# A change to a kernel

A Trainium2 kernel in raw Bass. Each change is traced through the code before it is run; then its result is given, and at the end why.

## The inputs

From the reference program:

~~~python
D_MODEL = 1024
BATCH = 1
SEQ = 1024
DEPTH = 2
HEAD_DIM = 64
POOL_WIDTH = D_MODEL // 4
POOL_WINDOWS = (2, 4, 8, 16)
N_POOL_GROUPS = len(POOL_WINDOWS)
POOL_GC = POOL_WIDTH // N_POOL_GROUPS
ATTN_WIDTH = D_MODEL - POOL_WIDTH
N_ATTN_HEADS = ATTN_WIDTH // HEAD_DIM
DIL_PATTERNS = ((128, 1), (512, 4), (2048, 16))
HEADS_PER_PATTERN = N_ATTN_HEADS // len(DIL_PATTERNS)
ROT_DIM = HEAD_DIM // 4
ROPE_THETA = 500000.0
BLK = 128
D_FF = 4 * D_MODEL
PLE_DIM = 256
EPS = 1e-6
DEPTH_2 = 1
ATT_HEAD_DIM = 64
D_ATT = D_MODEL // 2
N_ATT_HEADS = D_ATT // ATT_HEAD_DIM
D_CONV = D_MODEL // 2
N_CONV_GROUPS = 8
CONV_WIDTH = 31
Q_BLOCK = 128
LN_EPS = 1e-5
GATE_INIT_STD = 0.02
DEEPNORM_ALPHA = (2 * DEPTH_2) ** 0.25
DEEPNORM_BETA = (8 * DEPTH_2) ** -0.25
IN_WIDTHS = (D_ATT, D_ATT, D_ATT, D_ATT, D_CONV, D_CONV, D_CONV, D_MODEL, D_MODEL)
D_IN = sum(IN_WIDTHS)
_first_inputs = second_inputs
_narrow_inputs = second_inputs
_drawn_inputs = setup_inputs
def setup_inputs(seed=0):
    out = dict(first_inputs(seed))
    for name, value in second_inputs(seed + 1).items():
        if name != "x":
            out[name + "_2"] = value
    return out
def setup_inputs(seed=0):
    import zlib
    import numpy as np
    out = dict(_drawn_inputs(seed))
    spreads = {}
    factors = {'norm1': 4.762,
     'pool_scale': 5.034,
     'norm3': 200.0,
     'norm2': 8.0,
     'p': 4.289,
     'w_gate': 6.149,
     'w_ple': 4.282}
    for name, (base, spread) in spreads.items():
        noise = np.random.default_rng([zlib.crc32(name.encode()), seed]).standard_normal(out[name].shape)
        drawn = base * np.exp(spread * noise) if base else spread * noise
        out[name] = __import__('jax').numpy.asarray(drawn.astype(out[name].dtype))
    for name, factor in factors.items():
        out[name] = (out[name] * factor).astype(out[name].dtype)
    return out
~~~

## The kernel

This version passes the check below. Parts that the changes do not touch are left out, as marked.

~~~python
import math
import numpy as np
import concourse.bass as bass
from concourse import mybir
F32 = mybir.dt.float32
F32R = mybir.dt.float32r
I32 = mybir.dt.int32
ALU = mybir.AluOpType
ACT = mybir.ActivationFunctionType
P = 128
KC = 8
S = 1024
HALF = 512
# ... lines 14 to 19 left out
DEPTH = 2
PART_A, PART_B, FFN, GATE, PANELS = 20, 28, 36, 100, 108
BLOCKS, UP = 8, 4
UNITS = 6
GROUPS = 3
# ... lines 25 to 32 left out
def half_no(l, n, hf, ple=0):
# ... lines 34 to 37 left out
    else:
        assert n >= GATE
        m = GATE_AT + 4 * (n - GATE) + 2 * hf + ple
    return l * HALVES + m
def half_bank_no(no):
# ... lines 43 to 49 stand in the diff
        return None
    return max((n for n in range(max(no - 10, 0), no) if half_bank_no(n) == half_bank_no(no)), default=None)
def panel_end(g):
    l, n = divmod(g, PANELS)
# ... lines 54 to 58 left out
LAST = BLOCKS - 1
# ... lines 60 to 66 left out
def prods_before(l, n):
    b, r = divmod(n - FFN, 2 * UP)
# ... lines 69 to 74 left out
def use_drained(l, use):
    b, i = divmod(use, 24)
    if i < 2 * UP:
        return TAKEN * l + 32 * b + i + 1
    j, k = divmod(i - 2 * UP, 4)
# ... lines 80 to 90 left out
    return (len(table) * LAST + (LAST_HIDS if table in (HID_LOWS, HID_HIGHS) else 0)) * l
def hid_no(table, l, b, x, i):
    return hid_before(table, l) + len(table) * b + table.index((x, i))
# ... lines 94 to 102 stand in the diff
        at.setdefault(m, []).append((k, job))
    def put_a(u, *job):
        put(2 * PART_A + u // len(CHUNKS_A), u % len(CHUNKS_A), *job)
    put(3, 4, "stat", 0)
    put(5, 4, "stat", 1)
    for hf in range(2):
        put(UP_AT[hf], 7, "stat2", hf)
        put(GATE_AT + 2 * hf, 7, "stat3", hf)
        for c in range(2):
            put(late_at(1 + 2 * hf, c), 2, "turn_p", c, hf)
    for unit in range(UNITS - 1):
# ... lines 114 to 121 stand in the diff
    put(28, 3, "stat_in", 0)
    put(29, 4, "shares", 0)
    for hf in range(2):
        put(30 + 2 * hf, 0, "turn_w", 0, hf)
        put(30 + 2 * hf, 4, "spread", 0, hf, 0)
        put(31 + 2 * hf, 0, "spread", 0, hf, 1)
# ... lines 128 to 135 stand in the diff
        put_a(45 + 10 * hf, "turn_w", 1, hf)
        for g in range(GROUPS):
            put_a(48 + 10 * hf + 2 * g, "spread", 1, hf, g)
    for m in at:
        at[m].sort(key=lambda x: x[0])
# ... lines 141 to 166 left out
    at = HN3_ORDER.index((i, hf)) if kind == Y_HN3 else 2 * i + hf
    return Y_FIRST + l * (Y_ALL - 64) + (kind if kind == Y_HN2 else kind - 64) + at
def y_no(l, kind, i, hf):
    at = HN3_ORDER.index((i, hf)) if kind == Y_HN3 else 2 * i + hf
# ... lines 171 to 184 left out
ROUNDS = [(qb, part, min(HALF, P * (qb + 1) - HALF * part)) for qb in range(8) for part in range(1 + qb // 4)]
TURN_LAG, MEET_LAG = 2, 3
STEPS2 = len(ROUNDS) + MEET_LAG
def weave2():
    at = {}
    def put(m, k, *job):
        at.setdefault(m, []).append((k, job))
    put(0, 1, "stat", 0)
    put(1, 3, "stat", 1)
    for c in range(PAIRS):
        m0 = 2 * QKV + 6 * (c + 1)
# ... lines 196 to 202 left out
        at[m].sort(key=lambda x: x[0])
# ... lines 204 to 217 left out
def in_pattern(x, g):
    if g == 1:
        return x.rearrange("p (n i r) -> p r n i", n=2, i=128, r=4)
    if g == 2:
        return x.rearrange("p (i r) -> p r i", i=64, r=16)
    return x
# ... lines 224 to 235 left out
def has_prev(g, j):
    return (g == 0 and j > 0) or (g == 1 and j % 2 == 1)
def two_blocks(nc, x, p, positions, norm1, w_in, pool_w, pool_scale, w_out, norm2, w_up, w_down,
# ... lines 239 to 242 left out
    SCALE = 64 ** -0.5
# ... lines 244 to 246 left out
    def place(name, shape, dt=F32, at=None):
        size = 4 * int(np.prod(shape[1:]))
        offset = cursor[0] if at is None else at
        if at is None:
            cursor[0] += -(-size // 32) * 32
        return nc.alloc_sbuf_tensor_at(name, shape, dt, offset=offset)
    TILE = 4 * S
# ... lines 254 to 269 left out
    at_ple = cursor[0]
# ... lines 271 to 273 left out
    at_tmp = cursor[0]
# ... lines 275 to 278 left out
    ident = place("ident", [P, P])
# ... lines 280 to 283 left out
    gains = place("gains", [P, DEPTH, 3, KC])
    pool_gain = place("pool_gain", [P, DEPTH, 2])
# ... lines 286 to 294 left out
    assert cursor[0] <= nc.sbuf_usable_end, (cursor[0], nc.sbuf_usable_end)
    rope_c = place("rope_c", [P, S], at=at_h)
    rope_s = place("rope_s", [P, S], at=at_h + TILE)
    q_t = [place(f"q_t{i}", [P, S], at=at_h + (2 + 3 * i) * TILE) for i in range(2)]
    k_t = [place(f"k_t{i}", [P, S], at=at_h + (3 + 3 * i) * TILE) for i in range(2)]
    v_t = [place(f"v_t{i}", [P, 8, P], at=at_h + (4 + 3 * i) * TILE) for i in range(2)]
# ... lines 301 to 305 left out
    attn = [place("attn0", [P, 3, S], at=at_Q + 4 * TILE), place("attn1", [P, 3, S], at=at_Q + 10 * TILE)]
    shared_hi = [place("shared_hi0", [P, 3, S], F32R, at=at_Q + 7 * TILE), place("shared_hi1", [P, 3, S], F32R, at=at_P)]
    shared_lo = [place("shared_lo0", [P, 3, S], F32R, at=at_Q + 4 * TILE), place("shared_lo1", [P, 3, S], F32R, at=at_P + 3 * TILE)]
    swapped_rows = place("swapped_rows", [P, S], at=at_Q + 13 * TILE)
# ... lines 310 to 316 stand in the diff
    sel = place("sel", [P, GROUPS, P], F32R, at=at_spare + 512)
    row_stat = place("row_stat", [P, UNITS, 8, 4], at=at_spare + 2048)
    read_back = place("read_back", [P, 8, GROUPS, 4], at=at_spare + 2816)
    neg_max = place("neg_max", [P, 2, 2], at=at_spare + 3200)
    top = place("top", [P, 8, 2], at=at_spare + 3232)
    share = place("share", [P, 8, GROUPS, 2], at=at_spare + 3296)
    shared_sum = place("shared_sum", [P, 8, GROUPS, 2], at=at_spare + 3488)
    total = place("total", [P, 8, 2], at=at_spare + 3680)
    weights = place("weights", [P, 8, GROUPS, 2], at=at_spare + 3744)
# ... lines 326 to 336 left out
    p1_copy = place("p1_copy", [P, HALF], at=at_ple + 1024)
# ... lines 338 to 344 left out
    at_rope = at_ple
# ... lines 346 to 354 left out
    assert at_rstd + 4 * TILE <= at_spare + 4096
# ... lines 356 to 364 left out
    at_early = (at_rstd, at_rstd + 2048, at_ple, at_ple + 2048, at_ple + 4096, at_ple + 6144, at_ple + 8192, at_mask)
# ... lines 366 to 373 left out
    y_out = place("y_out", [P, 8, D], at=at_Q + 8 * TILE)
    stat_sum = place("stat_sum", [P, S], at=at_rope)
    ln_mean = place("ln_mean", [P, S], at=at_rope + TILE)
# ... lines 377 to 383 stand in the diff
    y_banks = bank[4:8] + bank[0:4]
    ffn_banks = bank[6:8] + bank[0:3]
    h_d = nc.dram_tensor("h_scratch", (DEPTH, KC, P, S), F32, kind="Internal").ap()
    stats_d = nc.dram_tensor("stats_scratch", (DEPTH, 2, S, GROUPS, 4), F32, kind="Internal").ap()
# ... lines 388 to 403 left out
    stats_out = sem("stats_out")
# ... lines 405 to 432 left out
    side_done = sem("side_done")
    scored = sem("scored")
    probs_turned = sem("probs_turned")
    attended = sem("attended")
# ... lines 437 to 447 left out
    exped = sem("exped")
    probs_taken = sem("probs_taken")
    attn_taken = sem("attn_taken")
# ... lines 451 to 461 left out
    masked = sem("masked")
    max_ready = sem("max_ready")
# ... lines 464 to 474 left out
    rows_empty = sem("rows_empty")
# ... lines 476 to 576 left out
    def step_no(l, unit, s):
        return (l * UNITS + unit) * STEPS + s
# ... lines 579 to 583 left out
    def _(sp):
        def load(g):
# ... lines 586 to 588 left out
            if g < ALL:
                l, n = divmod(g, PANELS)
                cols = slice((n - PART_A) % 8 * P, (n - PART_A) % 8 * P + P)
                if n < PART_A:
                    c, group = (n - 2) // 3 // GROUPS, (n - 2) // 3 % GROUPS
                    at = n if n < 2 else 2 + 6 * ((n - 2) % 3) + 2 * group + c
                    src = w_in_d[l][:, :, at * P:at * P + P]
# ... lines 596 to 599 left out
                elif n < FFN:
                    src = w_out_d[l][:, 3:8:2, cols]
                elif n < GATE:
# ... lines 603 to 608 left out
                    src = w_up_d[l][:, :, f:f + P]
                else:
                    src = w_gate_d[l][:, :, (n - GATE) * P:(n - GATE) * P + P]
            else:
                m = g - ALL
                if m < QKV:
                    src, f = w_in2_d, 16 + m // 2 + 4 * (m % 2)
                elif m < Z_ATT:
                    src, f = w_in2_d, (m - QKV) // 3 + 4 * ((m - QKV) % 3)
                elif m < G_ATT:
                    src, f = w_in2_d, 12 + m - Z_ATT
                elif m < Z_CONV:
                    src, f = (w_ap_d, (m - G_ATT) // 2) if m % 2 else (w_in2_d, 28 + (m - G_ATT) // 2)
                elif m < G_CONV:
                    src, f = w_in2_d, 24 + m - Z_CONV
                elif m < W_OUT2:
                    src, f = (w_cp_d, (m - G_CONV) // 2) if m % 2 else (w_in2_d, 36 + (m - G_CONV) // 2)
# ... lines 626 to 630 left out
                src = src[:, :, f * P:(f + 1) * P]
# ... lines 632 to 727 left out
        for dst, src in ((ln_gain, ln_g_2), (ln_shift, ln_b_2)):
# ... lines 729 to 737 left out
    def _(pool):
# ... lines 739 to 769 left out
        def split_pair(n):
            slot, nth, buf, raw = n % 2, pair_no(n), pair_no(n) % 2, pair_raw(n)
# ... lines 772 to 808 left out
        def window(dst, src, w, part=slice(0, P)):
# ... lines 810 to 846 left out
        def attention_consts(l):
# ... lines 848 to 855 left out
            blocks = sel_made[:].rearrange("p g (e m) -> p g e m", e=2)
# ... lines 857 to 912 left out
        pool.wait_ge(exped, DEPTH * UNITS * STEPS * 2)
# ... lines 914 to 960 left out
        def add_x(c):
# ... lines 962 to 965 left out
            for hf in range(2):
                cols = half_cols(hf)
                dst = x_early[c][hf][:] if c < 4 else x_late[:, c - 4, cols]
                g.tensor_tensor(dst, Q_hi[:, c, cols].bitcast(F32), Q_lo[:, c, cols].bitcast(F32), ALU.add).then_inc(x_added, 1)
# ... lines 970 to 984 left out
    def _(pe):
# ... lines 986 to 990 left out
        def operand(l, n, k, hf):
            cols = half_cols(hf)
            if n < PART_A:
                hi, lo, at, first = P_hi[:, k, cols], P_lo[:, k, cols], hn1_no(l, k, hf), n == 0
            elif n < PART_B:
# ... lines 996 to 1001 left out
                first = n == PART_A
            elif n < FFN:
                hi, lo, at, first = shared_hi[1][:, k, cols], shared_lo[1][:, k, cols], source_no(l, SHARED1, k, hf), n == PART_B
            elif n < GATE:
                hi, lo, at, first = Q_hi[:, k, cols], Q_lo[:, k, cols], source_no(l, HN2, k, hf), n == FFN
            else:
                hi, lo, at, first = Q_hi[:, k, cols], Q_lo[:, k, cols], source_no(l, HN3, k, hf), n == GATE
            if first:
# ... lines 1010 to 1029 left out
        def sum_features(l, hf, squares_summed, *job):
            side_starts(l, *job)
            pe.wait_ge(summed, squares_summed)
            t.matmul(side, ones[:], sumsq[:, half_cols(hf)], start=True, stop=True).then_inc(side_done, 1)
        def turn_v(l, unit, b):
            side_starts(l, "turn_v", unit, b)
            pe.wait_ge(half_free, half_no(l, 4 + 3 * unit, 1) + 1)
# ... lines 1037 to 1087 stand in the diff
            pe.wait_ge(pool_bd_loaded, 64 * (l + 1))
            t.matmul(side, pool_bd[:, c], pool_u[:, c, half_cols(hf)], start=True, stop=True).then_inc(side_done, 1)
        def turn_w(l, c, hf):
            side_starts(l, "turn_w", c, hf)
            pe.wait_ge(share_step, 8 * (2 * l + c) + 8)
            for j in range(4):
                mm = t.transpose(side[0:6, j * P:j * P + P], weights[:, 4 * hf + j].rearrange("p g e -> p (g e)"), ident[:])
            mm.then_inc(side_done, 1)
        def spread(l, c, hf, g):
            side_starts(l, "spread", c, hf, g)
# ... lines 1098 to 1104 stand in the diff
            for b in range(4):
                mm = t.transpose(side[:, b * P:b * P + P], p_raw[:, b, c * P:c * P + P], ident[:])
            mm.then_inc(side_done, 1)
        def woven(l, m, k):
            for at, job in WEAVE.get(m, ()):
# ... lines 1110 to 1116 left out
                elif kind == "stat3":
                    sum_features(l, args[0], max(sum_no(l, Y_HN3, i, args[0]) for i in range(KC)) + 1, *job)
# ... lines 1119 to 1125 stand in the diff
                    turn_w(l, *args)
                elif kind == "spread":
                    spread(l, *args)
                elif kind == "turn_p":
                    turn_p(l, *args)
        def turn_x(i):
            hf, k = divmod(i, KC)
# ... lines 1133 to 1135 left out
            for b in range(4):
                mm = t.transpose(x_banks[i % 2][:, b * P:b * P + P], x_raw[:, 4 * hf + b, k * P:k * P + P], ident[:])
            mm.then_inc(x_turned, 1)
        def half_starts(no):
            l, m = divmod(no, HALVES)
            if half_before(no) is not None:
# ... lines 1142 to 1147 stand in the diff
            half_starts(no)
            if no in (3, 4):
                pe.wait_ge(x_taken_act if no == 3 else x_taken_dve, KC)
            for k in range(kc):
# ... lines 1152 to 1156 left out
                mm = triple(bank[half_bank_no(no)], w_hi[:, slot, k], w_lo[:, slot, k], hi, lo, k == 0, k == kc - 1)
# ... lines 1158 to 1164 left out
        def use_starts(l, use):
            if use >= 5:
                pe.wait_ge(drained, use_drained(l, use - 5))
            elif use < 2:
                pe.wait_ge(probs_taken, (l + 1) * UNITS * STEPS)
                pe.wait_ge(attn_taken, (l + 1) * UNITS * STEPS)
# ... lines 1171 to 1173 left out
        def half_up(l, b, r, hf):
            n = FFN + 2 * UP * b + r
            g, begins = l * PANELS + n, hf == up_order(b, r)[0]
            slot, to = g % 2, use_starts(l, ffn_use(b, r, hf))
            for k in range(KC):
# ... lines 1179 to 1181 left out
                mm = triple(to, w_hi[:, slot, k], w_lo[:, slot, k], hi, lo, k == 0, k == KC - 1)
# ... lines 1183 to 1188 left out
        def pair_down(l, b, j):
            r = UP + j
            g = l * PANELS + FFN + 2 * UP * b + r
            slot, nth, buf = g % 2, pair_no(g), pair_no(g) % 2
            sums = {s: (w_hi[:, slot, 2 * i:2 * i + 2], w_lo[:, slot, 2 * i:2 * i + 2]) for i, s in enumerate((S1, S2, S3, S4))}
            parts = {A11: (row1_hi[buf][:, 0:2], row1_lo[buf][:, 0:2]), A12: (row1_hi[buf][:, 2:4], row1_lo[buf][:, 2:4]),
                     A22: (a22_hi[buf][:], a22_lo[buf][:]), **sums}
            to = {}
# ... lines 1197 to 1216 left out
        def plain_pair(l, j):
# ... lines 1218 to 1221 left out
            for k, (e, hf) in enumerate(PLAIN):
                to = use_starts(l, ffn_use(LAST, r, k))
# ... lines 1224 to 1265 left out
        def turn_v2(c, b):
            if c == 0:
                pe.wait_ge(rooted, stat_no(DEPTH, 0, 1) + 1)
# ... lines 1269 to 1275 left out
        def meet(c, g):
# ... lines 1277 to 1281 left out
            for kb in range(7, 5 - 2 * g, -1):
                at = max(0, 7 - kb - 2 * g) * P
                for e in range(2):
                    rows = slice(64 * e, 64 * e + 64)
# ... lines 1286 to 1288 left out
        def turn_weights(c, r):
            nth, blocks = len(ROUNDS) * c + r, ROUNDS[r][2] // P
# ... lines 1291 to 1299 left out
        def score(c, r):
# ... lines 1301 to 1305 left out
            first = S - P * (qb + 1) + HALF * part
            for e in range(2):
                rows = slice(64 * e, 64 * e + 64)
# ... lines 1309 to 1430 left out
    def _(act):
# ... lines 1432 to 1436 left out
        a.activation(deviation[:, 0:1], ones[:, 0:1], ACT.Copy).then_inc(table_warm, 1)
# ... lines 1438 to 1460 left out
        def upper(dst, gain, k, hf):
            cols = half_cols(hf)
            a.activation(dst[:, k, cols], h[:, k, cols], ACT.Copy, scale=gain[:, k:k + 1]).then_inc(hi_ready, 1)
        def root(l, hf, *job):
            cols = half_cols(hf)
            act.wait_ge(side_done, side_no(l, *job) + 1)
            if job[0] == "stat" and l:
                act.wait_ge(half_free, half_no(l - 1, PANELS - 1, hf) + 1)
            a.activation(rstd[:, cols], side, ACT.Sqrt, scale=1.0 / D, bias=small[:, 0:1]).then_inc(rooted, 1)
        act.wait_ge(gain0_loaded, 16)
        def copy_x(i):
            hf, k = divmod(i, KC)
            act.wait_ge(x_turned, i + 1)
            a.activation(h[:, k, half_cols(hf)], x_banks[0], ACT.Copy).then_inc(x_taken_act, 1)
        def upper_x(i):
            hf, k = divmod(i, KC)
# ... lines 1477 to 1498 left out
        a.activation(tables[:, 1], tables[:, 0], ACT.Copy, scale=-1.0).then_inc(sin_done, 1)
# ... lines 1500 to 1506 left out
        def take_v(l, unit, b):
            act.wait_ge(side_done, side_no(l, "turn_v", unit, b) + 1)
# ... lines 1509 to 1547 stand in the diff
            a.activation(pool_hi[:, c, half_cols(hf)], side, ACT.Copy, scale=pool_gain[:, l, c:c + 1]).then_inc(hi_ready, 1)
        def share_exp(l, c):
            act.wait_ge(share_step, 8 * (2 * l + c) + 3)
            a.activation(share[:], share[:], ACT.Exp, scale=SCALE).then_inc(shares_exped, 1)
        def take_rows(l, c, hf):
            act.wait_ge(side_done, side_no(l, "turn_w", c, hf) + 1)
            act.wait_ge(rows_empty, l + 1)
            a.activation(rows_hi, side[0:6, :], ACT.Copy).then_inc(rows_hi_ready, 1)
        def take_shared(l, c, hf, g):
            act.wait_ge(shared, 6 * (2 * l + c) + 3 * hf + g + 1)
            a.activation(shared_hi[c][:, g, half_cols(hf)], attn[c][:, g, half_cols(hf)], ACT.Copy).then_inc(hi_ready, 1)
        def take_p(l, c, hf):
            act.wait_ge(side_done, side_no(l, "turn_p", c, hf) + 1)
            if hf:
                act.wait_ge(p_ready, p_no(l, c, 0) + 1)
            a.activation(p_turned[:, c], side, ACT.Copy).then_inc(p_copied, 1)
            act.wait_ge(p_copied, p_no(l, c, hf) + 1)
            a.activation(P_hi[:, 6 + c, half_cols(hf)], p_turned[:, c], ACT.Copy).then_inc(p_hi_ready, 1)
        def woven(l, m):
            for _, job in WEAVE.get(m, ()):
                kind, args = job[0], job[1:]
                if kind in ("stat", "stat2", "stat3"):
                    if l or kind != "stat":
                        root(l, args[0], *job)
                elif kind == "turn_v":
# ... lines 1573 to 1579 stand in the diff
                    share_exp(l, *args)
                elif kind == "turn_w":
                    take_rows(l, *args)
# ... lines 1583 to 1586 left out
        def raise_hidden(l, b, r, s, hf):
            y, i, square_bank = y_hid(l, b, r, hf), r % 2, squares[y_hid(l, b, r, hf) % 2]
            def upper_of(x, source):
                a.activation(hid_hi[x][:, i], source, ACT.Copy).then_inc(hid_high, 1)
            def copy_to(x, source):
                a.activation(hid_sums[x][:, i], source, ACT.Copy).then_inc(hid_copied, 1)
# ... lines 1593 to 1613 left out
        def raise_last(l, r, hf):
# ... lines 1615 to 1619 left out
            a.activation(hid_hi[last_hid(r, hf)][:, r % 2], squares[y % 2], ACT.Copy).then_inc(hid_high, 1)
        def high_weights(l, b, j, part):
            n = l * PANELS + FFN + 2 * UP * b + UP + j
            nth, buf, raw = pair_no(n), pair_no(n) % 2, pair_raw(n)
            if part == 0:
# ... lines 1625 to 1627 left out
                a.activation(row1_hi[buf][:], raw[:, :, 0:P], ACT.Copy).then_inc(pair_hi, 1)
                a.activation(a22_hi[buf][:], raw[:, 2:4, P:], ACT.Copy).then_inc(pair_hi, 1)
            else:
                act.wait_ge(s_made, 4 * nth + 4)
                a.activation(w_hi[:, n % 2], w_sums[:, n % 2], ACT.Copy).then_inc(pair_hi, 1)
        def copy_product(l, b, j):
# ... lines 1634 to 1640 left out
            a.activation(p1_copy[:], ffn_banks[ffn_use(b, UP + j, 0) % 5], ACT.Copy).then_inc(p1_copied, 1)
# ... lines 1642 to 1646 left out
        for l in range(DEPTH):
            for m in range(2 * PART_B):
                woven(l, m)
            for f in range(KC):
                for hf in range(2):
                    act.wait_ge(half_free, half_no(l, PART_B + f, hf) + 1)
# ... lines 1653 to 1686 left out
        def xn_upper(pair):
            for k, hf in XN_PAIRS[pair]:
                act.wait_ge(normed, XN_AT[k, hf] + 1)
                a.activation(Q_hi[:, k, half_cols(hf)], h[:, k, half_cols(hf)], ACT.Copy).then_inc(xn_hi_ready, 1)
        def glu_gate(f, hf):
            act.wait_ge(half_free, half2_no(2 * f + 1, hf) + 1)
            a.activation(tmp[:], tmp[:], ACT.Sigmoid, bias=bias2[:, 20 + f:21 + f]).then_inc(glu_gated, 1)
# ... lines 1694 to 1705 left out
        def take_v2(c, b):
            act.wait_ge(v2_turned, 2 * c + b + 1)
            a.activation(v2[c % 2][:, 4 * b:4 * b + 4].rearrange("p j c -> p (j c)"), turn_banks[b], ACT.Copy).then_inc(v2_taken, 1)
        def take_met(c, g):
            act.wait_ge(z_met, 4 * c + g + 1)
            a.activation(att2[:, c, 256 * g:256 * g + 256], meet_bank[:, 0:256], ACT.Copy).then_inc(att_taken, 1)
        def take_turned(c, r):
            qb, part, n = ROUNDS[r]
            kb, blocks, at_query = 7 - qb + 4 * part, n // P, qb % 2 * P
# ... lines 1715 to 1718 left out
        def break_sticks(c, r):
# ... lines 1720 to 1723 left out
            a.activation(fail[:, nth % 2, :, 0:n], score_bank[:, :, 0:n], ACT.Sigmoid, scale=-1.0).then_inc(z_failed, 1)
# ... lines 1725 to 1749 left out
        def gate(m, col, func, dst=gate2[:]):
# ... lines 1751 to 1754 left out
        def branch_high(f):
            act.wait_ge(branched, f + 1)
            a.activation(branch_hi[:, f], conv_out[:, f], ACT.Copy).then_inc(hi2_ready, 1)
        def ln_square(k, src, n):
            act.wait_ge(ln_step, n)
            a.activation(aux[1][:], src, ACT.Square).then_inc(ln_squared, 1)
        def ln_deviation(n, width):
            act.wait_ge(ln_summed, n)
            a.activation(rstd[:], aux[1][:], ACT.Sqrt, scale=1.0 / width, bias=small[:, 3:4]).then_inc(ln_root, 1)
# ... lines 1764 to 1771 left out
        for k in range(4):
            act.wait_ge(ln_step, LN_SCALED1 + k)
            a.activation(conv_out[:, k], conv_out[:, k], ACT.Silu, scale=conv_par[:, 1, k:k + 1], bias=conv_par[:, 2, k:k + 1]).then_inc(ln_silued, 1)
# ... lines 1775 to 1779 left out
        def merged_high(k):
            act.wait_ge(merging, k + 1)
            a.activation(merged_hi[:, k], merged[:, k], ACT.Copy, scale=1.0 / ALPHA).then_inc(hi2_ready, 1)
# ... lines 1783 to 1788 left out
        for b in range(8):
            act.wait_ge(y_summed, b + 1)
            a.activation(y_out[:, b, 0:HALF], y_banks[b], ACT.Copy).then_inc(y_taken, 1)
        act.wait_ge(y_taken, 8)
        for b in range(8):
            act.wait_ge(y_stat_step, 8 + 4 * b + 2)
            a.activation(deviation[:, b:b + 1], y_mean_var[:, b, 1:2], ACT.Sqrt, bias=small[:, 4:5]).then_inc(y_root, 1)
# ... lines 1796 to 1801 left out
    def _(dve):
# ... lines 1803 to 1808 left out
        def angles():
# ... lines 1810 to 1820 left out
            for part in (PI_A, PI_B, PI_C):
                v.scalar_tensor_tensor(ang[:], turns[:], -part, ang[:], ALU.mult, ALU.add).then_inc(table_step, 1)
# ... lines 1823 to 1829 left out
        def add_square(k, hf, y, no, first=None):
# ... lines 1831 to 1866 left out
        def take_pool_input(l, n, hf):
# ... lines 1868 to 1871 left out
            v.tensor_tensor(pool_u[:, n, cols], bank[half_bank_no(no)], rstd[:, cols], ALU.mult).then_inc(half_free, 1)
        def rotation(l, unit, i, hf):
            return l * ROTATIONS + 4 * unit + 2 * i + hf
        def add_swapped(l, unit, i, hf):
            r, g = rotation(l, unit, i, hf), unit % GROUPS
            dst = half_pattern((q_t, k_t)[i][unit % 2][:], g, hf)
# ... lines 1878 to 1880 left out
            v.tensor_tensor(dst, dst, half_tokens(swapped_rows[:, half_cols(hf)], g), ALU.add).then_inc(rotated, 1)
        def take_qk(l, unit, i, hf):
            no, g, cols = half_no(l, 2 + 3 * unit + i, hf), unit % GROUPS, half_cols(hf)
# ... lines 1884 to 1888 left out
            v.tensor_tensor(half_pattern((q_t, k_t)[i][unit % 2][:], g, hf), half_tokens(bank[half_bank_no(no)], g), half_tokens(rope_c[:, cols], g), ALU.mult)\
# ... lines 1890 to 1892 left out
            v.tensor_tensor(rotation_tile(unit, hf)[:], bank[half_bank_no(no)], rope_s[:, cols], ALU.mult).then_inc(half_free, 1)
            if unit == 0 and (i or hf):
                add_swapped(l, unit, (2 * i + hf - 1) // 2, (2 * i + hf - 1) % 2)
        def take_v(l, unit, hf):
            no, g, cols = half_no(l, 4 + 3 * unit, hf), unit % GROUPS, half_cols(hf)
            if unit and hf == 0:
                dve.wait_ge(side_done, side_no(l, "turn_v", unit - 1, 1) + 1)
            dve.wait_ge(half_done, no + 1)
            v.tensor_tensor(half_pattern(v_feat[:], g, hf), half_tokens(bank[half_bank_no(no)], g), half_tokens(rstd[:, cols], g), ALU.mult).then_inc(half_free, 1)
            if hf:
# ... lines 1903 to 1912 stand in the diff
            m = mask[:].rearrange("p b k -> p (b k)")[:, 2 * P - n:2 * P] if g < 2 else mask_pair[:]
# ... lines 1914 to 1920 stand in the diff
        def lower_pool(l, c, hf):
            no, cols = source_no(l, POOLED, c, hf), half_cols(hf)
            dve.wait_ge(gains_loaded, 16 * 8)
            dve.wait_ge(hi_ready, no + 1)
            v.scalar_tensor_tensor(pool_lo[:, c, cols], side, pool_gain[:, l, c:c + 1], pool_hi[:, c, cols].bitcast(F32), ALU.mult, ALU.subtract)\
                .then_inc(source_ready, 1)
        def share_weights(l, c):
            first = 8 * (2 * l + c)
# ... lines 1929 to 1935 stand in the diff
            v.tensor_tensor(top[:], top[:], read_back[:, :, 2, 0:2], ALU.max).then_inc(share_step, 1)
            dve.wait_ge(share_step, first + 2)
            v.tensor_tensor(share[:], read_back[:, :, :, 0:2], peak, ALU.subtract).then_inc(share_step, 1)
            dve.wait_ge(shares_exped, 2 * l + c + 1)
            v.tensor_tensor(shared_sum[:], share[:], read_back[:, :, :, 2:4], ALU.mult).then_inc(share_step, 1)
            dve.wait_ge(share_step, first + 4)
            v.tensor_tensor(total[:], shared_sum[:, :, 0], shared_sum[:, :, 1], ALU.add).then_inc(share_step, 1)
            dve.wait_ge(share_step, first + 5)
            v.tensor_tensor(total[:], total[:], shared_sum[:, :, 2], ALU.add).then_inc(share_step, 1)
            dve.wait_ge(share_step, first + 6)
            v.reciprocal(total[:], total[:]).then_inc(share_step, 1)
            dve.wait_ge(share_step, first + 7)
            v.tensor_tensor(weights[:], share[:], inverse, ALU.mult).then_inc(share_step, 1)
        def lower_rows(l, c, hf):
            at = 2 * (2 * l + c) + hf
            dve.wait_ge(rows_hi_ready, at + 1)
            v.tensor_tensor(rows_lo, side[0:6, :], rows_hi.bitcast(F32), ALU.subtract).then_inc(rows_lo_ready, 1)
        def weigh(l, c, hf, g):
            cols, at = half_cols(hf), 6 * (2 * l + c) + 3 * hf + g
            no = source_no(l, SHARED1 if c else SHARED0, g, hf)
            if hf == 0:
                dve.wait_ge(attn_taken, step_no(l, 3 * c + g, STEPS - 1) + 1)
            dve.wait_ge(side_done, side_no(l, "spread", c, hf, g) + 1)
            v.tensor_tensor(attn[c][:, g, cols], side, attn[c][:, g, cols], ALU.mult).then_inc(shared, 1)
            dve.wait_ge(hi_ready, no + 1)
            v.tensor_tensor(shared_lo[c][:, g, cols], attn[c][:, g, cols], shared_hi[c][:, g, cols].bitcast(F32), ALU.subtract)\
                .then_inc(source_ready, 1)
        def woven(l, m):
            for _, job in WEAVE.get(m, ()):
                kind, args = job[0], job[1:]
                if kind == "stat2":
                    invert(l, 1, args[0])
# ... lines 1968 to 1978 stand in the diff
                    share_weights(l, *args)
                elif kind == "turn_w":
# ... lines 1981 to 2040 left out
        def add_pair(l, b, j):
            r, c0, c1 = UP + j, half_cols(0), half_cols(1)
            h0, h1 = h[:, 2 * j], h[:, 2 * j + 1]
            to = [ffn_banks[ffn_use(b, r, k) % 5] for k in range(4)]
# ... lines 2045 to 2049 left out
            def added_before(k):
                if b == 0:
                    dve.wait_ge(half_free, half_no(l, PART_B + 2 * j + 1, 1) + 1)
# ... lines 2053 to 2060 left out
            v.tensor_tensor(u2[:], p1_copy[:], to[1], ALU.add).then_inc(drained, 1)
            done(2)
            took(U2)
            v.tensor_tensor(u4[:], u2[:], to[2], ALU.add).then_inc(drained, 1)
            done(3)
            took(U4)
            v.tensor_tensor(u4[:], u4[:], to[3], ALU.add).then_inc(drained, 1)
# ... lines 2068 to 2072 left out
            v.tensor_tensor(h0[:, c0], h0[:, c0], to[0], ALU.add).then_inc(drained, 1)
            done(5)
            dve.wait_ge(h_added, h_no(l, b, j, C22) + 1)
            v.tensor_tensor(u4[:], u2[:], to[2], ALU.add).then_inc(drained, 1)
# ... lines 2077 to 2080 left out
            v.tensor_tensor(u2[:], u2[:], to[3], ALU.add).then_inc(drained, 1)
# ... lines 2082 to 2090 left out
        def add_to(l, n, hf, dst, old):
            no = half_no(l, n, hf)
            dve.wait_ge(half_done, no + 1)
            v.tensor_tensor(dst, bank[half_bank_no(no)], old, ALU.add).then_inc(half_free, 1)
        angles()
        for l in range(DEPTH):
# ... lines 2097 to 2113 left out
            for f in range(KC):
                for hf in range(2):
# ... lines 2116 to 2119 left out
                    dst = h[:, f, cols] if f < 2 else hx[:, f - 2, cols]
# ... lines 2121 to 2298 left out
        def ln_settled(wait=True):
# ... lines 2300 to 2404 left out
    arrays, args = {}, []
# ... lines 2406 to 2415 left out
~~~

## The check

Each version is built for the chip and then run in the instruction-level simulator with its race detector on. The run must end, and the outputs must be finite and agree with the reference within bounds. A version can fail by a data race, a semaphore race, a deadlock, NaN or inf, wrong values, a read of memory that it has not written, or a refusal by the build. The simulator fills memory that was never written with NaN and refuses most reads of bytes that still belong to an earlier tile.

## Change 1, to the kernel above

~~~diff
--- before.py
+++ after.py
@@ -43,7 +43,9 @@
     l, m = divmod(no, HALVES)
     if l < DEPTH and m >= GATE_AT:
         return (6, 7, 0, 1, 2)[(24 * BLOCKS + m - GATE_AT) % 5]
-    return (0, 1, 2, 6, 7)[m % 5] if m < (10 if l < DEPTH else 20) else m % 3
+    if m < (10 if l < DEPTH else 20):
+        return (0, 1, 2, 6, 7)[m % 5]
+    return m % 2 if l < DEPTH and m < 2 * PART_B else m % 3
 def half_before(no):
     l, m = divmod(no, HALVES)
     if l < DEPTH and GATE_AT <= m < GATE_AT + 5:
@@ -94,9 +96,11 @@
 def last_hid_no(table, l, r, hf):
     return hid_before(table, l) + len(table) * LAST + 2 * r + hf
 HN3_ORDER = [(2 * j + e, hf) for j in range(UP) for e, hf in PLAIN]
-STEPS, LAG = 8, 2
-def unit_parts(unit, s):
-    return ((unit - 1, s + STEPS), (unit, s)) if unit and s < LAG else ((unit, s),)
+STEPS, STOPS, LAG = 8, 4, 2
+def unit_parts(unit, i):
+    return ((unit - 1, i + STOPS), (unit, i)) if unit and i < LAG else ((unit, i),)
+def pair_of(i):
+    return 2 * i, 2 * i + 1
 def weave():
     at = {}
     def put(m, k, *job):
@@ -114,8 +118,9 @@
         m0 = 2 * (2 + 3 * (unit + 1))
         put(m0, 1, "turn_v", unit, 0)
         put(m0, 4, "turn_v", unit, 1)
-        for s in range(STEPS):
-            put(m0 + 1 + s // 2, 2 + 4 * (s % 2), "step", unit, s)
+        for i in range(STOPS):
+            k = 11 + 10 * i
+            put(m0 + k // KC, k % KC, "step", unit, i)
     for c in range(2):
         for hf in range(2):
             put(26 + c, 0 + 4 * hf, "pool", c, hf)
@@ -128,8 +133,8 @@
         put(31 + 2 * hf, 4, "spread", 0, hf, 2)
     put_a(1, "turn_v", 5, 0)
     put_a(4, "turn_v", 5, 1)
-    for s in range(STEPS + LAG):
-        put_a(8 + 3 * s, "step", 5, s)
+    for i in range(STOPS + LAG):
+        put_a(8 + 7 * i, "step", 5, i)
     put_a(36, "stat_in", 1)
     put_a(41, "shares", 1)
     for hf in range(2):
@@ -310,7 +315,8 @@
     probs = place("probs", [P, 2, 2, 256], at=at_Q + 14 * TILE)
     rows = place("rows", [P, HALF], F32R, at=at_Q + 15 * TILE)
     rows_hi, rows_lo = rows[0:6, :], rows[32:38, :]
-    probs_t = place("probs_t", [P, 2, 256], at=at_tmp)
+    probs_t = place("probs_t", [P, 2, 2, 256], at=at_ple + 1024)
+    assert at_tmp == at_ple + 3072
     v_feat = place("v_feat", [P, S], at=at_sumsq)
     mask_pair = place("mask_pair", [P, P], at=at_spare)
     sel_made = place("sel_made", [P, GROUPS, P], at=at_spare + 512)
@@ -377,7 +383,7 @@
     ring = [nc.alloc_psum_tensor(f"ring{i}", [P, S], F32) for i in range(2)]
     aux = [nc.alloc_psum_tensor(f"aux{i}", [P, S], F32) for i in range(2)]
     bank = [(ring + aux)[b // 2][:, HALF * (b % 2):HALF * (b % 2) + HALF] for b in range(8)]
-    side, scores, turned, attend_bank = bank[3], bank[4:6], bank[6], bank[7]
+    side, scores, turned, attend_bank = bank[3], bank[4:6], (bank[6], bank[2]), bank[7]
     squares = bank[4:6]
     score_bank, turn_banks, meet_bank = aux[0][:].rearrange("p (e n) -> p e n", e=2), (bank[6], bank[3]), bank[7]
     x_banks = bank[6:8]
@@ -1037,51 +1043,54 @@
             for j in range(4):
                 mm = t.transpose(side[:, j * P:j * P + P], v_feat[:, (4 * b + j) * P:(4 * b + j) * P + P], ident[:])
             mm.then_inc(side_done, 1)
-        def turn_probs(l, unit, s):
-            j, g = s - 1, unit % GROUPS
-            pe.wait_ge(exped, 2 * step_no(l, unit, j) + 2)
-            if step_no(l, unit, j):
-                pe.wait_ge(probs_taken, step_no(l, unit, j))
+        def turn_probs(l, unit, j):
+            g, no = unit % GROUPS, step_no(l, unit, j)
+            pe.wait_ge(exped, 2 * no + 2)
+            if no >= 2:
+                pe.wait_ge(probs_taken, no - 1)
             for e in range(2):
                 for b in range(2 if has_prev(g, j) else 1):
-                    mm = t.transpose(turned[:, 256 * e + b * P:256 * e + b * P + P], probs[:, j % 2, e, b * P:b * P + P], ident[:])
+                    mm = t.transpose(turned[j % 2][:, 256 * e + b * P:256 * e + b * P + P], probs[:, j % 2, e, b * P:b * P + P], ident[:])
             mm.then_inc(probs_turned, 1)
-        def attend(l, unit, s):
-            j, g, buf = s - 2, unit % GROUPS, unit % 2
-            pe.wait_ge(probs_taken, step_no(l, unit, j) + 1)
-            if step_no(l, unit, j):
-                pe.wait_ge(attn_taken, step_no(l, unit, j))
+        def attend(l, unit, j):
+            g, buf, no, cols = unit % GROUPS, unit % 2, step_no(l, unit, j), slice(j % 2 * P, j % 2 * P + P)
+            pe.wait_ge(probs_taken, no + 1)
+            if no >= 2:
+                pe.wait_ge(attn_taken, no - 1)
             blocks = (j - 1, j) if has_prev(g, j) else (j,)
             for e in range(2):
                 rows = slice(64 * e, 64 * e + 64)
                 for b, jj in enumerate(blocks):
-                    mm = t.matmul(attend_bank[rows, 0:P], v_t[buf][:, jj, rows],
-                                  probs_t[:, e, b * P:b * P + P], start=(b == 0), stop=(b == len(blocks) - 1))
+                    mm = t.matmul(attend_bank[rows, cols], v_t[buf][:, jj, rows],
+                                  probs_t[:, j % 2, e, b * P:b * P + P], start=(b == 0), stop=(b == len(blocks) - 1))
             mm.then_inc(attended, 1)
         def score_block(l, unit, j):
-            g, buf = unit % GROUPS, unit % 2
+            g, buf, no, at = unit % GROUPS, unit % 2, step_no(l, unit, j), j % 2 * 256
             if j == 0:
                 pe.wait_ge(rotated, l * ROTATIONS + 4 * unit + 4)
                 if unit == 0:
                     pe.wait_ge(summed, sum_no(l, Y_HN2, 0, 0))
-            if step_no(l, unit, j):
-                pe.wait_ge(masked, 2 * step_no(l, unit, j))
+            if no >= 2:
+                pe.wait_ge(masked, 2 * (no - 1))
             first = j - 1 if has_prev(g, j) else j
             for e in range(2):
                 rows = slice(64 * e, 64 * e + 64)
-                mm = t.matmul(scores[e][:, 0:(j + 1 - first) * P], q_t[buf][rows, j * P:j * P + P],
+                mm = t.matmul(scores[e][:, at:at + (j + 1 - first) * P], q_t[buf][rows, j * P:j * P + P],
                               k_t[buf][rows, first * P:(j + 1) * P], start=True, stop=True)
             mm.then_inc(scored, 1)
-        def attention_steps(l, parts):
-            for unit, s in parts:
-                if 1 <= s <= STEPS:
-                    turn_probs(l, unit, s)
-            for unit, s in parts:
-                if s >= 2:
-                    attend(l, unit, s)
-            for unit, s in parts:
-                if s < STEPS:
-                    score_block(l, unit, s)
+        def attention_stop(l, parts):
+            for unit, i in parts:
+                if 1 <= i <= STOPS:
+                    for j in pair_of(i - 1):
+                        turn_probs(l, unit, j)
+            for unit, i in parts:
+                if i >= 2:
+                    for j in pair_of(i - 2):
+                        attend(l, unit, j)
+            for unit, i in parts:
+                if i < STOPS:
+                    for j in pair_of(i):
+                        score_block(l, unit, j)
         def mix_channels(l, c, hf):
             side_starts(l, "pool", c, hf)
             pe.wait_ge(mix_done, 2 * l + 2)
@@ -1098,7 +1107,7 @@
             pe.wait_ge(rows_lo_ready, 2 * (2 * l + c) + hf + 1)
             pe.wait_ge(attn_consts, l + 1)
             pe.wait_ge(sel_step, 5 * l + 5)
-            t.matmul(side, sel[0:38, g], rows[0:38, :], start=True, stop=True).then_inc(side_done, 1)
+            t.matmul(side, sel[:, g], rows[:], start=True, stop=True).then_inc(side_done, 1)
         def turn_p(l, c, hf):
             side_starts(l, "turn_p", c, hf)
             pe.wait_ge(p_loaded, 16 * (2 * l + hf + 1))
@@ -1119,7 +1128,7 @@
                 elif kind == "turn_v":
                     turn_v(l, *args)
                 elif kind == "step":
-                    attention_steps(l, unit_parts(*args))
+                    attention_stop(l, unit_parts(*args))
                 elif kind == "pool":
                     mix_channels(l, *args)
                 elif kind == "turn_w":
@@ -1142,6 +1151,8 @@
                 pe.wait_ge(half_free, half_before(no) + 1)
             elif l < DEPTH and m >= GATE_AT:
                 pe.wait_ge(drained, use_drained(l, 24 * BLOCKS + m - GATE_AT - 5))
+            elif l < DEPTH and m == 2 * PART_B:
+                pe.wait_ge(probs_taken, (l + 1) * UNITS * STEPS)
         def half(l, n, hf):
             no, g = half_no(l, n, hf), l * PANELS + n
             slot, kc = g % 2, chunks_of(g)
@@ -1509,39 +1520,44 @@
             if unit < 2 and b == 0:
                 act.wait_ge(spilled[4 + 3 * unit], 16 * (l + 1))
             a.activation(v_t[unit % 2][:, 4 * b:4 * b + 4].rearrange("p j c -> p (j c)"), side, ACT.Copy).then_inc(v_taken, 1)
-        def attention_step(l, unit, s):
+        def take_attended(l, unit, j):
             c, g = divmod(unit, GROUPS)
-            if s >= 2:
-                j = s - 2
-                act.wait_ge(attended, step_no(l, unit, j) + 1)
-                src, dst = attend_bank[:, 0:P], attn[c][:, g]
+            act.wait_ge(attended, step_no(l, unit, j) + 1)
+            src, dst = attend_bank[:, j % 2 * P:j % 2 * P + P], attn[c][:, g]
+            if g == 0:
+                dst = dst[:, j * P:j * P + P]
+            elif g == 1:
+                dst = in_pattern(dst, 1)[:, j // 2, j % 2]
+            else:
+                src, dst = src.rearrange("p (r i) -> p r i", r=2), in_pattern(dst, 2)[:, 2 * j:2 * j + 2]
+            a.activation(dst, src, ACT.Copy).then_inc(attn_taken, 1)
+        def exp_block(l, unit, j):
+            c, g = divmod(unit, GROUPS)
+            n = 2 * P if has_prev(g, j) else P
+            act.wait_ge(max_ready, step_no(l, unit, j) + 1)
+            for e in range(2):
+                x_ = probs[:, j % 2, e, 0:n]
+                a.activation(x_, x_, ACT.Exp, scale=SCALE, bias=neg_max[:, j % 2, e:e + 1],
+                             accum_out=row_stat[:, unit, j, 2 + e:3 + e]).then_inc(exped, 1)
+            if j == STEPS - 1:
+                act.wait_ge(exped, 2 * step_no(l, unit, j) + 2)
+                to = stats_d[l, c]
                 if g == 0:
-                    dst = dst[:, j * P:j * P + P]
+                    act.dma_start(to.rearrange("(j p) g f -> p j g f", p=P)[:, :, 0], row_stat[:, unit]).then_inc(stats_out, 16)
                 elif g == 1:
-                    dst = in_pattern(dst, 1)[:, j // 2, j % 2]
+                    act.dma_start(to.rearrange("(n p r) g f -> p r n g f", n=2, r=4)[:, :, :, 1],
+                                  row_stat[:, unit].rearrange("p (r n) f -> p r n f", n=2)).then_inc(stats_out, 16)
                 else:
-                    src, dst = src.rearrange("p (r i) -> p r i", r=2), in_pattern(dst, 2)[:, 2 * j:2 * j + 2]
-                a.activation(dst, src, ACT.Copy).then_inc(attn_taken, 1)
-            if s < STEPS:
-                j = s
-                n = 2 * P if has_prev(g, j) else P
-                act.wait_ge(max_ready, step_no(l, unit, j) + 1)
-                for e in range(2):
-                    x_ = probs[:, j % 2, e, 0:n]
-                    a.activation(x_, x_, ACT.Exp, scale=SCALE, bias=neg_max[:, j % 2, e:e + 1],
-                                 accum_out=row_stat[:, unit, j, 2 + e:3 + e]).then_inc(exped, 1)
-                if s == STEPS - 1:
-                    act.wait_ge(exped, 2 * step_no(l, unit, s) + 2)
-                    to = stats_d[l, c]
-                    if g == 0:
-                        act.dma_start(to.rearrange("(j p) g f -> p j g f", p=P)[:, :, 0], row_stat[:, unit]).then_inc(stats_out, 16)
-                    elif g == 1:
-                        act.dma_start(to.rearrange("(n p r) g f -> p r n g f", n=2, r=4)[:, :, :, 1],
-                                      row_stat[:, unit].rearrange("p (r n) f -> p r n f", n=2)).then_inc(stats_out, 16)
-                    else:
-                        for q in range(2):
-                            act.dma_start(to.rearrange("(i j q) g f -> q i j g f", j=8, q=2)[q][:, :, 2],
-                                          row_stat[64 * q:64 * q + 64, unit]).then_inc(stats_out, 16)
+                    for q in range(2):
+                        act.dma_start(to.rearrange("(i j q) g f -> q i j g f", j=8, q=2)[q][:, :, 2],
+                                      row_stat[64 * q:64 * q + 64, unit]).then_inc(stats_out, 16)
+        def attention_stop(l, unit, i):
+            if i >= 2:
+                for j in pair_of(i - 2):
+                    take_attended(l, unit, j)
+            if i < STOPS:
+                for j in pair_of(i):
+                    exp_block(l, unit, j)
         def take_pool(l, c, hf):
             act.wait_ge(side_done, side_no(l, "pool", c, hf) + 1)
             act.wait_ge(gains_loaded, 16 * 8)
@@ -1573,7 +1589,7 @@
                     take_v(l, *args)
                 elif kind == "step":
                     for part in unit_parts(*args):
-                        attention_step(l, *part)
+                        attention_stop(l, *part)
                 elif kind == "pool":
                     take_pool(l, *args)
                 elif kind == "shares":
@@ -1903,10 +1919,11 @@
                 add_swapped(l, unit, 1, 1)
         def take_probs(l, unit, j):
             n = 2 * P if has_prev(unit % GROUPS, j) else P
-            dve.wait_ge(probs_turned, step_no(l, unit, j) + 1)
-            if step_no(l, unit, j):
-                dve.wait_ge(attended, step_no(l, unit, j))
-            v.tensor_copy(probs_t[:, :, 0:n], turned.rearrange("p (e k) -> p e k", e=2)[:, :, 0:n]).then_inc(probs_taken, 1)
+            no = step_no(l, unit, j)
+            dve.wait_ge(probs_turned, no + 1)
+            if no >= 2:
+                dve.wait_ge(attended, no - 1)
+            v.tensor_copy(probs_t[:, j % 2, :, 0:n], turned[j % 2].rearrange("p (e k) -> p e k", e=2)[:, :, 0:n]).then_inc(probs_taken, 1)
         def take_scores(l, unit, s):
             g, at = unit % GROUPS, step_no(l, unit, s)
             n = 2 * P if has_prev(g, s) else P
@@ -1914,7 +1931,7 @@
             dve.wait_ge(attn_consts, l + 1)
             dve.wait_ge(scored, at + 1)
             for e in range(2):
-                v.tensor_tensor_reduce(out=probs[:, s % 2, e, 0:n], in0=scores[e][:, 0:n], in1=m, scale=1.0, scalar=-3.0e38,
+                v.tensor_tensor_reduce(out=probs[:, s % 2, e, 0:n], in0=scores[e][:, s % 2 * 256:s % 2 * 256 + n], in1=m, scale=1.0, scalar=-3.0e38,
                                        op0=ALU.add, op1=ALU.max, accum_out=row_stat[:, unit, s, e:e + 1]).then_inc(masked, 1)
             dve.wait_ge(masked, 2 * at + 2)
             v.tensor_scalar(neg_max[:, s % 2], row_stat[:, unit, s, 0:2], -SCALE, None, ALU.mult).then_inc(max_ready, 1)
@@ -1929,7 +1946,7 @@
             peak = top[:].rearrange("p j (g e) -> p j g e", g=1).broadcast_to([P, 8, GROUPS, 2])
             inverse = total[:].rearrange("p j (g e) -> p j g e", g=1).broadcast_to([P, 8, GROUPS, 2])
             if c == 0:
-                v.memset(rows[0:38, :].bitcast(F32), 0.0).then_inc(rows_empty, 1)
+                v.memset(rows[:].bitcast(F32), 0.0).then_inc(rows_empty, 1)
             dve.wait_ge(stats_in, 16 * (2 * l + c + 1))
             v.tensor_tensor(top[:], read_back[:, :, 0, 0:2], read_back[:, :, 1, 0:2], ALU.max).then_inc(share_step, 1)
             dve.wait_ge(share_step, first + 1)
@@ -1968,11 +1985,13 @@
                 elif kind == "stat3":
                     invert(l, 2, args[0])
                 elif kind == "step":
-                    for unit, s in unit_parts(*args):
-                        if 1 <= s <= STEPS:
-                            take_probs(l, unit, s - 1)
-                        if s < STEPS:
-                            take_scores(l, unit, s)
+                    for unit, i in unit_parts(*args):
+                        if 1 <= i <= STOPS:
+                            for j in pair_of(i - 1):
+                                take_probs(l, unit, j)
+                        if i < STOPS:
+                            for j in pair_of(i):
+                                take_scores(l, unit, j)
                 elif kind == "pool":
                     lower_pool(l, *args)
                 elif kind == "shares":
~~~

### Trace

1. Hunks in order.
 - `half_bank_no`: halves 10 to 55 of a layer use banks 0 and 1 by `m % 2`; bank 2 leaves the rotation there.
 - `STEPS, STOPS, LAG = 8, 4, 2`, `unit_parts`, `pair_of`: blocks go in pairs, four stops per unit.
 - `weave`: stop i at chunk `11 + 10 * i`; unit 5 at `8 + 7 * i`.
 - `probs_t`: [P,2,2,256] at `at_ple + 1024`, 4096 bytes.
 - `turned`: banks 6 and 2.
 - PE: `turn_probs`, `attend`, `score_block` wait two steps back; scores and attend results get column halves by parity.
 - `spread`: all 128 rows of `sel` and `rows`; `memset` of all `rows`.
 - `half_starts`: half 56 waits `probs_taken`.
 - ACT and DVE: matching pair loops.

2. Bank 2 going in. Unit 0 has m0 = 10; stop 0 is at (11,3), and stop 1 at (12,5) transposes j = 0 into bank 6 and j = 1 into bank 2. Their previous users are halves 8 and 7. Half 12 has bank 0, its predecessor is half 10, and `pe.wait_ge(half_free, half_before(no) + 1)` therefore asks for 11 drained halves before that stop, so 7, 8 and 9 are empty.

3. Bank 2 coming out. Half 56 has 56 % 3 = 2 and none of halves 46 to 55 has bank 2, so `half_before` is None. The new `pe.wait_ge(probs_taken, (l + 1) * UNITS * STEPS)` covers the last read of `turned[1]`. Half 57 follows 54 on bank 0, and 58 follows 55 on bank 1. The last three halves before the feed-forward part, 69 to 71, keep banks 0, 1 and 2.

4. Does the two-bank rotation deadlock? Half m needs DVE to have drained m-2. The printed DVE waits reach back: `take_v` at half 8+6·unit wants `turn_v(unit - 1, 1)`, issued at half 4+6·unit. No printed wait looks forward. The DVE main loop is left out, so its exact interleaving cannot be read.

5. The stop pipeline. Stop (u,0) gives (u-1,4),(u,0): transposes of blocks 6,7, attends of 4,5, scores of 0,1. Stop (u,1) gives transposes of u's 0,1, attends of u-1's 6,7, scores of 2,3. Unit 5 runs to i = 5, ending with attends of 6,7. Each block is transposed, taken and attended once. In one stop PE needs `exped` and `probs_taken` from the preceding stop; DVE's `attended, no - 1` is for a pair attended in the same PE stop. No cycle appears.

6. `probs`. `take_scores(2i)` overwrites parity 0, last read by the transpose of 2i-2. DVE ran `take_probs(2i-2)` just before, behind `dve.wait_ge(probs_turned, no + 1)`. `turned[j % 2]` is reused after `probs_taken >= no - 1`, which covers step no-2, and eight steps per unit keep the parity across units. `probs_t[:, j % 2]` likewise has `attended >= no - 1`. These three are ordered.

7. Placement. `probs_t` covers `at_ple + 1024` to `+5120`, which is `p1_copy` (2048 bytes) plus 2048 bytes at `at_tmp`. `p1_copy` belongs to the feed-forward part: its first banks wait for all `probs_taken` and `attn_taken`. Other tenants of that region are in left-out lines. The old scratch held only the `at_tmp` half, so the lower half is not settled by the print.

8. `rows` and `sel`. `rows[:]` is now zeroed whole, and `rows_lo_ready` orders that before `spread`. `sel_made[:]` is viewed over all partitions, but its writers are left out. Both operands start at partition 0 with K = 128, a legal matmul.

9. Late work. `stat_in` 1 stays at 36 while the stats leave ACT at 29; for `stat_in` 0, (28,3) follows unit 2's last exp at (27,1). `weigh` for g = 2, c = 0 sits at (31,4), after the last attends at (30,5). For c = 1 the attends at 43 precede the first `spread` at 48. The order holds.

10. Scores, with numbers. For step 0 (`at` = 0) PE writes `scores[0][:, 0:128]` in bank 4, then `scores[1]` in bank 5, and increments `scored` to 1. Step 1 has no masked wait, since `if no >= 2:` fails; it writes `scores[0][:, 256:512]`, the same bank 4 on all four quadrants. DVE, released by `dve.wait_ge(scored, at + 1)`, reads `scores[0][:, 0:n]` in bank 4. Is anything between that read and step 1's write?

11. For step 3 the wait is `masked >= 4`, steps 0 and 1. Step 2's reads would make it 6. PE issues blocks 2 and 3 back to back, so the read of step 2 and the write of step 3 are unordered in bank 4, then bank 5. The removed wait `masked, 2 * step_no(...)` was what held them apart. A last trip, block 7, is the same with block 6.

12. Do disjoint columns excuse this? The Trainium skill's page "PSUM — Partial Sum Buffer" says no: two engines on one bank and quadrant at once raise `PSUM_COLLISION`, disjoint columns included, and guards must go by bank and quadrant. `e` is kept in separate banks, which does not help the parity halves.

13. `attend` repeats it. Block j+1 writes `attend_bank[rows, 128:256]` in bank 7 after `attn_taken >= no - 1`, while ACT's `take_attended` of block j reads columns 0 to 127 of bank 7. The old wait for step no-1 is gone. `turned` is safe, having two banks.

14. Ranking: the first meeting is the score pair 0,1 at unit 0's stop 0, where PE has no intervening wait and DVE is released as step 1 starts; then the attend pair. Unseen tenants of `at_ple + 1024` and unseen `sel` rows come after. Values and address-level ordering otherwise look sound, so a detector that goes by bytes would let it through. The forecast is a PSUM bank conflict in banks 4 and 5.

Verdict before the run: it fails with a data race (chance of passing: 42 in 100).

### Result

The version failed with a data race.

~~~text
PsumBankConflict: PSUM bank conflict (core 0): DVE READ(aux0) and the earlier PE WRITE(aux0) both use PSUM bank 4, partitions 0-31, and nothing orders them: the earlier instruction is PE instruction #353 and engine DVE is only synchronized with PE instructions through #352.
Prior Instruction I-4749 :  PE Matmult out=[dt.float32@aux0_set+256:[[1024, 128], [1, 256]]] in=[dt.float32@k_t0_84_set:[[1024, 64], [1, 256]], dt.float32@q_t0_82_set+128:[[1024, 64], [1, 128]]] start_tensor_calc=True stop_tensor_calc=True tile_size=(64, 128) tile_position=(0, 0) 
Current Instruction I-24866 : DVE TENSOR_TENSOR_REDUCE_ADD_MAX wait:S[scored]>=1 out=[dt.float32@probs_100_set:[[1024, 128], [1, 128]], dt.float32@row_stat_107_set:[[192, 128], [1, 1]]] in=[dt.float32@aux0_set:[[1024, 128], [1, 128]], dt.float32@mask_67_set+128:[[256, 128], [1, 128]], -300000000000000000000000000000000000000, 1] isa_opcode=174 verify=True op_name=TENSOR_TENSOR_REDUCE_ADD_MAX rd1_en=True subdim=0 shape=CustomDveShape.TTSS imm2=0.0 row=1 perf_max=0 stateful=False 
~~~

## Trying a fix

Step 10 found this: PE #353 is step 1 writing `aux0` from column 256, the DVE reduction waiting `scored` >= 1 reads step 0 in bank 4, ordered only through #352. A repair can guard whole pairs, both directions, also in `attend_bank` (step 13), keeping two-block stops.

~~~diff
--- before.py
+++ after.py
@@ -1057,5 +1057,5 @@
             pe.wait_ge(probs_taken, no + 1)
             if no >= 2:
-                pe.wait_ge(attn_taken, no - 1)
+                pe.wait_ge(attn_taken, no - j % 2)
             blocks = (j - 1, j) if has_prev(g, j) else (j,)
             for e in range(2):
@@ -1072,5 +1072,5 @@
                     pe.wait_ge(summed, sum_no(l, Y_HN2, 0, 0))
             if no >= 2:
-                pe.wait_ge(masked, 2 * (no - 1))
+                pe.wait_ge(masked, 2 * (no - j % 2))
             first = j - 1 if has_prev(g, j) else j
             for e in range(2):
@@ -1523,5 +1523,5 @@
         def take_attended(l, unit, j):
             c, g = divmod(unit, GROUPS)
-            act.wait_ge(attended, step_no(l, unit, j) + 1)
+            act.wait_ge(attended, step_no(l, unit, j - j % 2) + 2)
             src, dst = attend_bank[:, j % 2 * P:j % 2 * P + P], attn[c][:, g]
             if g == 0:
@@ -1930,5 +1930,5 @@
             m = mask[:].rearrange("p b k -> p (b k)")[:, 2 * P - n:2 * P] if g < 2 else mask_pair[:]
             dve.wait_ge(attn_consts, l + 1)
-            dve.wait_ge(scored, at + 1)
+            dve.wait_ge(scored, at - s % 2 + 2)
             for e in range(2):
                 v.tensor_tensor_reduce(out=probs[:, s % 2, e, 0:n], in0=scores[e][:, s % 2 * 256:s % 2 * 256 + n], in1=m, scale=1.0, scalar=-3.0e38,
~~~

DVE and ACT now start reading a pair only after PE has written both blocks, and PE starts the next pair only after every read of the last. Both blocks are issued within one PE stop, and the reads awaited belong to the previous stop, so the printed order gives no cycle. Unit boundaries keep even counts. What remains is hidden: other tenants of `at_ple + 1024`, unseen rows of `sel`, and the two-bank rotation, which the first failure came too early to test. Chance of passing: 77 in 100.

The patched version passed the check.

The run confirms the ordering in the simulator; the patched version was not run on a chip. The patch cures the fault, giving up the overlap of PE and the reader inside one pair. The `attend_bank` half was never tested alone. The forecast calls the other tenants of `at_ple + 1024` hidden, but some are printed: `stat_sum` starts at `at_rope = at_ple`, and `at_early` has slots there.

## Why change 1 failed

The deciding rule comes from the Trainium skill's PSUM page, and the checker applies it: guard by bank and quadrant, since disjoint columns still collide. Before the change, the `masked, 2 * step_no(l, unit, j)` wait made PE hold each block until the one before it had been read. A chip would be harmed if the accesses overlap: status 1004 and mostly wrong values read (not run).

The trace in hindsight. The forecast was right. Step 10 decided it, naming the exact pair; step 12 supplied the rule.

Step 4's "Half m needs DVE to have drained m-2" fails for halves 10 and 11, whose predecessors are 5 and 6. Step 7's "Other tenants of that region are in left-out lines" is false: `stat_sum` is printed at `at_rope = at_ple`, and `at_early` has slots there.

Step 11 names only the removed `masked` wait. Before the change, `turn_probs` in the same stop also waited on `exped` for the block before, which follows the reads of that block, so scoring two blocks in one stop gave up that order too.

Steps 4, 7 and 8 left doubts on hidden lines; the patched version kept those edits and passed in the simulator. Step 13's second fault, in bank 7, is absent there: the `attn_taken` and `attended` waits changed.

To carry over. When a loosened wait lets two engines reach one PSUM bank, check that no two of them may access the same quadrant of it at once, reads against reads included; order by bank and quadrant, not by columns.
